# A change to a kernel

A Trainium2 kernel in raw Bass. Each change is traced through the code before it is run; then its result is given, and at the end why.

## The inputs

From the reference program:

~~~python
D_MODEL = 1024
BATCH = 1
SEQ = 256
DEPTH = 2
N_MEM = 256
D_FF = 2816
EPS = 1e-6
GLA_HEADS = 4
GLA_DK = D_MODEL // 2 // GLA_HEADS
GLA_DV = D_MODEL // GLA_HEADS
GLA_GATE_RANK = 16
GLA_GATE_TAU = 16.0
GLA_CHUNK = 64
MLA_HEADS = 8
MLA_Q_RANK = 384
MLA_KV_RANK = 256
MLA_NOPE = 128
MLA_ROPE = 64
MLA_DV = 128
ROPE_BASE = 10000.0
Q_BLOCK = 128
MEM_HEADS = 4
MEM_DH = 128
MEM_Q_WIDTH = MEM_HEADS * MEM_DH
MIX_WIDTH = D_MODEL + MEM_Q_WIDTH
GLA_WIDTHS = (GLA_HEADS * GLA_DK, GLA_HEADS * GLA_DK, GLA_HEADS * GLA_DV,
              GLA_GATE_RANK, GLA_HEADS * GLA_DV, MEM_Q_WIDTH)
GLA_IN = sum(GLA_WIDTHS)
GLA_SPLITS = tuple(int(c) for c in np.cumsum(GLA_WIDTHS)[:-1])
MLA_WIDTHS = (MLA_Q_RANK, MLA_KV_RANK, MLA_ROPE, MEM_Q_WIDTH)
MLA_IN = sum(MLA_WIDTHS)
MLA_SPLITS = tuple(int(c) for c in np.cumsum(MLA_WIDTHS)[:-1])
N_GLA = (DEPTH + 1) // 2
N_MLA = DEPTH // 2
RET_HEADS = 4
RET_QK_DIM = 128
RET_V_DIM = 256
MLSTM_HEADS = 4
MLSTM_QK_DIM = 128
def setup_inputs(seed=0):
    out = dict(first_inputs(seed))
    for name, value in second_inputs(seed + 1).items():
        if name != "x":
            out[name + "_2"] = value
    return out
def setup_inputs(seed=0):
    import zlib
    import numpy as np
    out = dict(_drawn_inputs(seed))
    spreads = {}
    factors = {'ffn1_norm': 3.849,
     'ffn2_norm': 5.106,
     'mix_norm': 2.693,
     'mem_norm': 8.0,
     'memq_norm': 8.0,
     'memk_norm': 8.0,
     'gla_b_alpha': 2.801,
     'gla_out_norm': 5.767,
     'mla_q_norm': 8.0,
     'mla_kv_norm': 8.0,
     'mla_qn_norm': 8.0,
     'mla_qr_norm': 8.0,
     'mla_kn_norm': 8.0,
     'mla_kr_norm': 8.0,
     'b_merge_2': 8.0,
     'conv_b_2': 8.0,
     'ret_norm_g_2': 26.29,
     'mlstm_norm_g_2': 190.991}
    for name, (base, spread) in spreads.items():
        noise = np.random.default_rng([zlib.crc32(name.encode()), seed]).standard_normal(out[name].shape)
        drawn = base * np.exp(spread * noise) if base else spread * noise
        out[name] = __import__('jax').numpy.asarray(drawn.astype(out[name].dtype))
    for name, factor in factors.items():
        out[name] = (out[name] * factor).astype(out[name].dtype)
    return out
~~~

## The kernel

This version passes the check below. Parts that the changes do not touch are left out, as marked.

~~~python
from contextlib import ExitStack
import numpy as np
import concourse.bass as bass
from concourse import mybir
F32 = mybir.dt.float32
F32R = mybir.dt.float32r
BF16 = mybir.dt.bfloat16
U32 = mybir.dt.uint32
ACT = mybir.ActivationFunctionType
ALU = mybir.AluOpType
AX_X = mybir.AxisListType.X
P = 128
T = 256
D = 1024
DT = D // P
FF = 2816
FPAIRS = FF // 256
SLOT = 2048
# ... lines 19 to 25 stand in the diff
GLA_C = 64
GLA_TAU = 16.0
LAYERS = 2
DEEP_ALPHA = (2 * LAYERS) ** 0.25
NEG = -3.0e38
FFN_SLOTS = 3 * FPAIRS
GLA_IN_SLOTS = 1 + 10 + 4
MEM_SLOTS = 2 + 2
MLA_IN_SLOTS = 5
MLA_UP_SLOTS = 3 + 1 + 1
WOUT_SLOTS = 6
PROJ_SLOTS = 4
IN2_SLOTS = 4 + 1 + 4 * 7
PAIRS2 = IN2_SLOTS - 1
_n = [0]
# ... lines 41 to 51 left out
FFN_END = {3: B2, 4: B2 + LAYER2_SLOTS, 5: B2 + 2 * LAYER2_SLOTS}
assert SLOTS % RING == 0 and LAYER2_SLOTS % RING == 0 and B2 % RING == 0
PARAMS = {}
# ... lines 55 to 59 left out
NPARAM = sum(w for _, w in PARAMS.values())
# ... lines 61 to 80 left out
def build(nc, d_slots, d_x, d_mem, d_params, d_params2, d_consts, d_lngb, d_out):
    with ExitStack() as ctx:
# ... lines 83 to 87 left out
        whi = sb("whi", [P, RING, SLOT], F32R)
        wlo = sb("wlo", [P, RING, SLOT], F32R)
# ... lines 90 to 94 left out
        params = sb("params", [P, NPARAM])
# ... lines 96 to 104 left out
        ps = ctx.enter_context(nc.psum_tensor("ps", [P, 8, 512], F32))
# ... lines 106 to 108 left out
        def par(name, i=0):
            o, _ = PARAMS[name]
            return params[:, o + i:o + i + 1]
# ... lines 112 to 138 left out
        loaded = sem("loaded")
        raw_full = [sem(f"raw_full{j}") for j in range(RING)]
        hi_ready, lo_ready, slot_used = sem("hi_ready"), sem("lo_ready"), sem("slot_used")
# ... lines 142 to 144 left out
        ffn_mul, ffn_hh, ffn_hl = sem("ffn_mul"), sem("ffn_hh"), sem("ffn_hl")
        fin_hi, fin_lo, fin_step, fin_sq = sem("fin_hi"), sem("fin_lo"), sem("fin_step"), sem("fin_sq")
        first_sq, first_add = sem("first_sq"), sem("first_add")
        piece_full = [[sem(f"piece{c}_{i}") for i in range(PIECES - 1)] + [raw_full[c]] for c in range(3)]
        x_full = [sem(f"x_full{i}") for i in range(PIECES)]
# ... lines 150 to 172 left out
        down_half, out_half = sem("down_half"), sem("out_half")
        ln_sum, ln_stats, ln_mean, ln_rstd, ln_centred = (
            sem("ln_sum"), sem("ln_stats"), sem("ln_mean"), sem("ln_rstd"), sem("ln_centred"))
# ... lines 176 to 184 left out
        def act_hi(act, c, r=0):
# ... lines 186 to 189 left out
            act.activation(whi[:, j], raw[:, j], ACT.Copy).then_inc(hi_ready, 1)
        def dve_lo(dve, c, r=0):
            j = c % RING
            dve.wait_ge(hi_ready, c + 1 + 3 * r)
            dve.tensor_tensor(wlo[:, j], raw[:, j], whi[:, j].bitcast(F32), ALU.subtract).then_inc(lo_ready, 1)
        PIECE = SLOT // PIECES
        def act_piece_hi(act, c, i):
            act.wait_ge(piece_full[c][i], 16)
            w = slice(i * PIECE, (i + 1) * PIECE)
            act.activation(whi[:, c, w], raw[:, c, w], ACT.Copy).then_inc(hi_ready if i == PIECES - 1 else piece_hi, 1)
        def dve_piece_lo(dve, c, i):
            if i == PIECES - 1:
                dve.wait_ge(hi_ready, c + 1)
            else:
                dve.wait_ge(piece_hi, (PIECES - 1) * c + i + 1)
            w = slice(i * PIECE, (i + 1) * PIECE)
            dve.tensor_tensor(wlo[:, c, w], raw[:, c, w], whi[:, c, w].bitcast(F32), ALU.subtract)\
                .then_inc(lo_ready if i == PIECES - 1 else piece_lo, 1)
        def pe_piece(pe, c, k):
            i, part = divmod(k, DT // PIECES)
            if part == 0:
                if i == PIECES - 1:
                    pe.wait_ge(lo_ready, c + 1)
                else:
                    pe.wait_ge(piece_lo, (PIECES - 1) * c + i + 1)
        def pe_weight(pe, out, j, o, hi, lo, start, stop, n=P):
            pe.matmul(out, whi[:, j, o:o + n], hi, start=start, stop=False, skip_group_check=True)
            pe.matmul(out, whi[:, j, o:o + n], lo, start=False, stop=False, skip_group_check=True)
            return pe.matmul(out, wlo[:, j, o:o + n], hi, start=False, stop=stop, skip_group_check=True)
# ... lines 219 to 231 left out
        def pe_pairs_first(pe, outs, js, ready_hi, ready_lo):
            blocks = [(out[:, m * T:(m + 1) * T], j, m * P) for out, j in zip(outs, js) for m in range(2)]
            for k in range(DT):
                ready_hi(k)
                for b, (out, j, o) in enumerate(blocks):
                    w = slice(k * 256 + o, k * 256 + o + P)
                    pe.matmul(out, whi[:, j, w], in_hi[:, k], start=(k == 0 and b % 2 == 0), stop=False,
                              skip_group_check=True)
                    pe.matmul(out, wlo[:, j, w], in_hi[:, k], start=False, stop=False, skip_group_check=True)
                ready_lo(k)
                for b, (out, j, o) in enumerate(blocks):
                    w = slice(k * 256 + o, k * 256 + o + P)
                    last = pe.matmul(out, whi[:, j, w], in_lo[:, k], start=False, stop=False, skip_group_check=True)
                    if k == DT - 1 and b % 2:
                        last.then_inc(slot_used, 1)
        def pe_pair_tok(pe, out, j, at=range(DT)):
            for t in range(2):
                o = out[:, t * 256:(t + 1) * 256]
                for k in range(DT):
                    w_hi, w_lo = whi[:, j, k * 256:(k + 1) * 256], wlo[:, j, k * 256:(k + 1) * 256]
# ... lines 252 to 256 left out
        def pe_acc_last(pe, j, hi, lo):
            for b in range(4):
                for m in (2 * b, 2 * b + 1):
                    for kk in range(2):
                        last = pe_weight(pe, acc[:, m], j, kk * D + m * P, hi(kk), lo(kk), False, False)
                last.then_inc(acc_bank if b < 3 else slot_used, 1)
        def pe_acc_slot(pe, j, hi, lo, first=False):
            for kk in range(2):
                for m in range(DT):
                    last = pe_weight(pe, acc[:, m], j, kk * D + m * P, hi(kk), lo(kk),
                                     first and kk == 0 and m % 2 == 0, False)
            return last
        def act_split(act, src, hi):
            act.activation(hi, src, ACT.Copy).then_inc(split_hi, 1)
        def dve_split(dve, n, src, hi, lo):
            dve.wait_ge(split_hi, n + 1)
            dve.tensor_tensor(lo, src, hi.bitcast(F32), ALU.subtract).then_inc(split_lo, 1)
# ... lines 274 to 283 left out
        def pe_rms(pe, n, plan, mat=None, squares=None):
            if squares is None:
# ... lines 286 to 288 left out
            for out, tiles in plan:
                for i, t in enumerate(tiles):
                    last = pe.matmul(out, ones if mat is None else mat, t, start=(i == 0), stop=(i == len(tiles) - 1),
                                     skip_group_check=True)
            last.then_inc(rms_pe, 1)
        SQUARE_STEPS = 7
        def pool_squares(pool, n, ready, src, sq, step, done):
            first = n * (SQUARE_STEPS - 1)
            for i in range(4):
# ... lines 298 to 301 left out
                if i:
                    pool.wait_ge(step, first + 2 * i)
                    pool.tensor_tensor(sq[:, 0:2], sq[:, 0:2], v, ALU.add).then_inc(done if i == 3 else step, 1)
# ... lines 305 to 311 left out
        h_hi = sb("h_hi", [P, 2, T], F32R)
        h_lo = sb("h_lo", [P, 2, T], F32R)
        LASTF = FPAIRS - 1
        last_hi, last_lo = in_hi[:, 8:10], in_lo[:, 8:10]
# ... lines 316 to 322 left out
        def pe_ffn(pe, f, c, r3, parts=None, between=None):
# ... lines 324 to 333 left out
            def down(i, s, i3, hi, lo, first=False):
                pe.wait_ge(lo_ready, c + s + 1 + 3 * r3 + 3 * i3)
                pe.wait_ge(ffn_hl, fb + i + 1)
                pe_acc_slot(pe, (c + s) % RING, lambda kk: hi[:, kk], lambda kk: lo[:, kk], first).then_inc(slot_used, 1)
            if is_first(f):
                def ready(k):
                    pe_piece(pe, 0, k)
                    pe.wait_ge(fin_lo, k + 1)
                pe_pair_first(pe, gate0_ps, 0, range(DT), ready).then_inc(slot_used, 1)
                pe_pair_first(pe, up0_ps, 1, range(DT), lambda k: pe_piece(pe, 1, k)).then_inc(slot_used, 1)
            else:
                hi_part, lo_part = parts or (lambda k: pe.wait_ge(fin_hi, DT * f + k + 1),
                                             lambda k: pe.wait_ge(fin_lo, DT * f + k + 1))
                pe.wait_ge(lo_ready, c + 2 + 3 * r3)
                pe_pairs_first(pe, (gate0_ps, up0_ps), (c % RING, (c + 1) % RING), hi_part, lo_part)
            if parts is None:
                pe.wait_ge(fin_sq, f + 1)
                for k in range(2):
                    last = pe.matmul(ffn_sums, ones, sq_ffn[:, k], start=(k == 0), stop=(k == 1), skip_group_check=True)
# ... lines 353 to 358 left out
            down(0, 4, 0, h_hi, h_lo, True)
            peel = PEEL if is_first(f) else 0
            for i in range(1, 1 + peel):
# ... lines 362 to 365 left out
                down(i, 4, i, h_hi, h_lo)
            with pe.Fori(1 + peel, LASTF) as i:
                gate(i + 1, 2, i, gate_ps)
                up(i + 1, 3, i, up_ps)
                down(i, 4, i, h_hi, h_lo)
            pe.wait_ge(lo_ready, c + FFN_SLOTS + 3 * r3)
            pe.wait_ge(ffn_hl, fb + FPAIRS)
            pe_acc_last(pe, (c + FFN_SLOTS - 1) % RING, lambda kk: last_hi[:, kk], lambda kk: last_lo[:, kk])
        x_tok = x[:, :, :].rearrange("p a b -> p (a b)").rearrange("p (t h n) -> p t h n", t=2, h=2)
# ... lines 375 to 388 left out
        def pe_turn_y(pe, m, t):
            for h in range(2):
                pe.wait_ge(y_done, 4 * m + 2 * t + h + 1)
                for k in range(4):
                    last = pe.transpose(turn_bank(m, t, h)[:, k * P:(k + 1) * P], x_tok[:, t, h, k * P:(k + 1) * P], ident)
# ... lines 394 to 399 left out
        def dve_tok_lo(dve, m, t):
            for h in range(2):
                k, a = slice(4 * h, 4 * h + 4), slice(t * P, (t + 1) * P)
# ... lines 403 to 405 left out
        def pe_tok_half(pe, out, w_hi, w_lo, t, m=None, pause=None, then=None):
            a, o = slice(t * P, (t + 1) * P), out[:, t * 256:(t + 1) * 256]
            for g in range(2):
                if m is not None:
                    pe.wait_ge(tok_hi, 4 * m + 2 * t + g + 1)
                for k in range(4 * g, 4 * g + 4):
                    if k == pause:
                        then()
                    w = slice(k * 256, k * 256 + 256)
                    pe.matmul(o, in_hi[:, k, a], w_hi[:, w], start=(k == 0), stop=False, skip_group_check=True)
                    pe.matmul(o, in_hi[:, k, a], w_lo[:, w], start=False, stop=False, skip_group_check=True)
                if m is not None:
                    pe.wait_ge(tok_lo, 4 * m + 2 * t + g + 1)
                for k in range(4 * g, 4 * g + 4):
                    w = slice(k * 256, k * 256 + 256)
                    last = pe.matmul(o, in_lo[:, k, a], w_hi[:, w], start=False, stop=(k == DT - 1), skip_group_check=True)
            return last
        def pe_first_pair(pe, outs, m):
            w = [(first_hi(u), first_lo(u)) for u in range(2)]
            pe_tok_half(pe, outs[0], *w[0], 0, m)
            pe_tok_half(pe, outs[1], *w[1], 0, None, 6, lambda: pe_turn_y(pe, m, 1))
            pe_tok_half(pe, outs[0], *w[0], 1, m).then_inc(slot_used, 1)
            pe_tok_half(pe, outs[1], *w[1], 1).then_inc(slot_used, 1)
        def pe_down_part(pe, j, hi, lo, t, h, first=False):
            o, a = ps[:, 2 * t + h, :], slice(t * P, (t + 1) * P)
            for kk in range(2):
                w = slice(kk * D + h * 512, kk * D + h * 512 + 512)
                pe.matmul(o, hi[:, kk, a], whi[:, j, w], start=(first and kk == 0), stop=False, skip_group_check=True)
                pe.matmul(o, hi[:, kk, a], wlo[:, j, w], start=False, stop=False, skip_group_check=True)
                last = pe.matmul(o, lo[:, kk, a], whi[:, j, w], start=False, stop=False, skip_group_check=True)
            return last
        def pe_ffn_tok(pe, f, c, m_in, m_out):
            fb = f * FPAIRS
            up0_ps, ffn_sums = ffn_banks(f)
            def gate(i, s, i3):
                pe.wait_ge(lo_ready, c + s + 1 + 3 * i3)
                pe.wait_ge(ffn_silu, fb + i)
                pe_pair(pe, gate_ps, (c + s) % RING).then_inc(slot_used, 1)
            def up(i, s, i3):
                pe.wait_ge(lo_ready, c + s + 1 + 3 * i3)
                pe.wait_ge(ffn_mul, fb + i)
                pe_pair(pe, up_ps, (c + s) % RING).then_inc(slot_used, 1)
            def down(i, s, i3, first=False):
                pe.wait_ge(lo_ready, c + s + 1 + 3 * i3)
                pe.wait_ge(ffn_hl, fb + i + 1)
                for t in range(2):
                    for h in range(2):
                        last = pe_down_part(pe, (c + s) % RING, h_hi, h_lo, t, h, first)
                last.then_inc(slot_used, 1)
            pe.wait_ge(lo_ready, c + 2)
            if m_in is None:
                pe_pairs_first(pe, (gate0_ps, up0_ps), (c % RING, (c + 1) % RING),
                               lambda k: pe.wait_ge(fin_hi, DT * f + k + 1), lambda k: pe.wait_ge(fin_lo, DT * f + k + 1))
                pe.wait_ge(fin_sq, f + 1)
                for k in range(2):
                    last = pe.matmul(ffn_sums, ones, sq_ffn[:, k], start=(k == 0), stop=(k == 1), skip_group_check=True)
# ... lines 462 to 470 left out
            else:
# ... lines 472 to 474 left out
                for kk in range(2):
                    for t in range(2):
                        last = pe.transpose(ps[:, 3, kk * T + t * P:kk * T + (t + 1) * P],
                                            hidden[:, t * 256 + kk * P:t * 256 + (kk + 1) * P], ident)
                last.then_inc(h_turned, 1)
                up(0, 3, 0)
            down(0, 4, 0, True)
            with pe.Fori(1, LASTF - 1) as i:
                gate(i + 1, 2, i)
                up(i + 1, 3, i)
                down(i, 4, i)
            gate(LASTF, 2, LASTF - 1)
            up(LASTF, 3, LASTF - 1)
            s9, s10 = c + FFN_SLOTS - 2, c + FFN_SLOTS - 1
            pe.wait_ge(lo_ready, s9 + 1)
            pe.wait_ge(ffn_hl, fb + LASTF)
            for h in range(2):
                pe_down_part(pe, s9 % RING, h_hi, h_lo, 0, h)
            pe.wait_ge(lo_ready, s10 + 1)
            pe.wait_ge(ffn_hl, fb + LASTF + 1)
            for h in range(2):
                pe_down_part(pe, s10 % RING, last_hi, last_lo, 0, h).then_inc(down_half, 1)
            for h in range(2):
                last = pe_down_part(pe, s9 % RING, h_hi, h_lo, 1, h)
            last.then_inc(slot_used, 1)
# ... lines 500 to 506 stand in the diff
            else:
                dve.wait_ge(down_half, 3 * (f - 3) + 2 * t + h + 1)
        def act_ffn_in_tile(act, gain, k):
            act.activation(in_hi[:, k], x[:, k], ACT.Copy, scale=par(gain, k)).then_inc(fin_hi, 1)
        def act_ffn_in(act, gain, tiles):
            for k in range(DT):
                tiles(act, k)
                act_ffn_in_tile(act, gain, k)
        def dve_ffn_in(dve, f, gain, k):
            dve.wait_ge(fin_hi, DT * f + k + 1)
            dve.scalar_tensor_tensor(in_lo[:, k], x[:, k], par(gain, k), in_hi[:, k].bitcast(F32), ALU.mult, ALU.subtract)\
                .then_inc(fin_lo, 1)
        def pool_ffn_in(pool, f, tiles):
            pool_squares(pool, f - 1, lambda k: tiles(pool, k), x, sq_ffn, fin_step, fin_sq)
# ... lines 521 to 523 left out
        def dve_first_sum(dve):
            dve.wait_ge(first_sq, 1)
            for i in range(1, 4):
# ... lines 527 to 529 left out
                dve.tensor_tensor(sq_ffn[:, 0:2], sq_ffn[:, 0:2], sq_ffn[:, 2 * i:2 * i + 2], ALU.add)\
                    .then_inc(first_add if i < 3 else fin_sq, 1)
        def act_ffn(act, f, c, r3, normed, after_first=None, then=None):
# ... lines 533 to 541 left out
            def hidden_hi(i, used, hi):
                act.wait_ge(ffn_mul, fb + i + 1)
                if used is not None:
                    act.wait_ge(slot_used, used + c + 3 * r3)
                act.activation(flat(hi), hidden, ACT.Copy).then_inc(ffn_hh, 1)
            if is_first(f):
                act_first_squares(act)
                for i in range(PIECES):
# ... lines 550 to 553 left out
            if normed:
                act_log_exp(act)
                act.wait_ge(fin_sums, f + 1)
                act.activation(stat[:, :], ffn_banks(f)[1], ACT.Ln, scale=1.0 / D, bias=eps[:, 0:1]).then_inc(fin_log, 1)
# ... lines 558 to 561 left out
            if normed:
                hidden_hi(0, None, h_hi)
            else:
                act.wait_ge(h_turned, f - 3)
                act.activation(flat(h_hi), ps[:, 3, :], ACT.Copy).then_inc(ffn_hh, 1)
            peel = PEEL if is_first(f) else 0
            def round(i):
# ... lines 569 to 571 left out
                hidden_hi(i, 2 + 3 * i, h_hi)
# ... lines 573 to 575 left out
            if after_first is not None:
# ... lines 577 to 581 left out
            if f in (3, 4):
                act_first_hi(act, FFN_END[f], 0)
            hidden_hi(LASTF, None, last_hi)
            if then is not None:
                then(act)
            if f in (3, 4):
                act_first_hi(act, FFN_END[f] + 1, 1)
# ... lines 589 to 591 left out
        def dve_ffn(dve, f, c, r3, normed, before_last=None, then=None):
# ... lines 593 to 600 left out
            def mul(i, up_slots, src=up_ps):
# ... lines 602 to 606 left out
                dve.wait_ge(ffn_hl, fb + i)
                dve.tensor_tensor(hidden, silu_t, src, ALU.mult).then_inc(ffn_mul, 1)
            def hidden_lo(i, hi, lo):
                dve.wait_ge(ffn_hh, fb + i + 1)
                src = ps[:, 3, :] if isinstance(i, int) and i == 0 and not normed else hidden
                dve.tensor_tensor(flat(lo), src, flat(hi).bitcast(F32), ALU.subtract).then_inc(ffn_hl, 1)
            if is_first(f):
                dve_first_sum(dve)
                for i in range(PIECES):
# ... lines 616 to 624 left out
            hidden_lo(0, h_hi, h_lo)
            with dve.Fori(1, LASTF) as i:
# ... lines 627 to 630 left out
                hidden_lo(i, h_hi, h_lo)
                dve_lo(dve, c + 4, r3 + i)
            if before_last is not None:
# ... lines 634 to 637 left out
            hidden_lo(LASTF, last_hi, last_lo)
            if then is not None:
                then(dve)
            if f in (3, 4):
                dve_first_lo(dve, FFN_END[f], 0)
# ... lines 643 to 645 left out
        def dve_add(dve, i, slots, scale, then=None):
            for k in range(DT):
# ... lines 648 to 651 left out
                dve.scalar_tensor_tensor(x[:, k], acc[:, k], scale, x[:, k], ALU.mult, ALU.add).then_inc(x_done, 1)
                if then is not None and k:
                    then(k - 1)
            if then is not None:
# ... lines 656 to 671 left out
        def pe_scores(pe, n, b, products):
            for h in range(ATT_HEADS[n]):
                for t in range(2):
                    pairs = products(h, t)
                    for i, (q, k) in enumerate(pairs):
                        last = pe.matmul(att_tile(n, att_ps(n, b), t)[:, h], q, k[:, 0:att_keys(n, t)], start=(i == 0),
                                         stop=(i == len(pairs) - 1), skip_group_check=True)
# ... lines 679 to 688 left out
        def pe_attend(pe, n, b, probs_t, value):
            out, src = banks(b, ATT_HEADS[n] // 2, ATT_HEADS[n], T), att_view(n, probs_t)
            pe.wait_ge(att_act[n], AA("copied"))
            for h in range(ATT_HEADS[n]):
                pe.matmul(out[:, h], value(h, 0), src[:, h, 0:T], start=True, stop=False, skip_group_check=True)
                o = out[:, h, P:T] if n in ATT_MLA else out[:, h]
                last = pe.matmul(o, value(h, 1), src[:, h, T:], start=False, stop=True, skip_group_check=True)
            last.then_inc(att_pe[n], 1)
        def dve_att_max(dve, n, b, probs):
# ... lines 698 to 700 left out
            if n in ATT_MLA:
                dve.tensor_tensor(att_view(n, probs), src, bcast(const("causal"), ATT_HEADS[n]), ALU.add).then_inc(att_masked, 1)
# ... lines 703 to 734 left out
        def dve_att_parts(dve, n, sp, b, k0, at, m):
            dve_split(dve, sp, banks(b, ATT_HEADS[n] // 2, ATT_HEADS[n], T)[:, k0:k0 + m], in_hi[:, at:at + m], in_lo[:, at:at + m])
        def pe_out_part(pe, c, i, at, kk, ms):
            j = (c + i) % RING
            if kk == 0:
                pe.wait_ge(lo_ready, c + i + 1)
            a_hi, a_lo = in_hi[:, at[2 * i + kk]], in_lo[:, at[2 * i + kk]]
            for m in ms:
                last = pe_weight(pe, acc[:, m], j, kk * D + m * P, a_hi, a_lo, i == 0 and kk == 0 and m % 2 == 0, False)
            return last
        def pe_out_last(pe, c, at):
            i = WOUT_SLOTS - 1
            pe.wait_ge(lo_ready, c + i + 1)
            pe_acc_last(pe, (c + i) % RING, lambda kk: in_hi[:, at[2 * i + kk]], lambda kk: in_lo[:, at[2 * i + kk]])
        def pe_out(pe, c, i, at):
            pe.wait_ge(lo_ready, c + i + 1)
            pe_acc_slot(pe, (c + i) % RING, lambda kk: in_hi[:, at[2 * i + kk]], lambda kk: in_lo[:, at[2 * i + kk]])\
# ... lines 752 to 771 left out
        def pe_mem_sums(pe):
            pe.wait_ge(mem_sq_done, 1)
            pe.wait_ge(fin_log, 1)
            for k in range(2):
                last = pe.matmul(mem_sums, ones, mem_sq[:, k], start=(k == 0), stop=(k == 1), skip_group_check=True)
            last.then_inc(mem_sums_done, 1)
        def act_mem_factor(act):
            act_log_exp(act)
            act.wait_ge(mem_sums_done, 1)
            act.activation(stat_mem[:, :], mem_sums, ACT.Ln, scale=1.0 / D, bias=eps[:, 0:1]).then_inc(mem_log, 1)
# ... lines 782 to 805 left out
        def act_mem(act, c, n, e):
# ... lines 807 to 820 left out
            act_rms_factor(act, RMS_MIX[n], sums_main, stat[:, :], D)
# ... lines 822 to 834 left out
        def pool_mix_squares(pool, n):
            pool.wait_ge(mix_sq, 4 * n + 1)
            for i in range(1, 4):
# ... lines 838 to 840 left out
                pool.tensor_tensor(sq_main[:, 0:2], sq_main[:, 0:2], sq_main[:, 2 * i:2 * i + 2], ALU.add)\
# ... lines 842 to 897 left out
        def pe_gla(pe):
# ... lines 899 to 915 left out
            for h in range(HEADS):
                last = pe.matmul(z_ps[:, h], w_alpha[:, h * P:(h + 1) * P], g_low,
                                 start=True, stop=True, skip_group_check=True)
# ... lines 919 to 926 left out
            for h in range(HEADS):
                q0 = h * T
                for t in (1, 0):
                    pe.matmul(ps[:, h, (1 - t) * P:(2 - t) * P], g_ke[:, q0 + t * P:q0 + (t + 1) * P],
                              g_qe[:, q0 + t * P:q0 + (t + 1) * P], start=True, stop=True, skip_group_check=True)
                qi = lambda n: g_qi[:, q0 + n * GLA_C:q0 + (n + 1) * GLA_C]
                pe.matmul(ps[:, h, 256:320], g_k1[:, q0:q0 + P], qi(1), start=True, stop=True, skip_group_check=True)
                pe.matmul(ps[:, h, 320:384], g_k2[:, h], qi(2), start=True, stop=True, skip_group_check=True)
                pe.matmul(ps[:, h, 384:448], g_k3[:, h], qi(3), start=True, stop=True, skip_group_check=True)
                last = pe.matmul(ps[:, h, 448:512], g_k1[:, q0 + P:q0 + 2 * P], qi(3), start=True, stop=True,
                                 skip_group_check=True)
# ... lines 938 to 941 left out
            for h in range(HEADS):
                v = lambda t: g_v[:, t, h * 256:(h + 1) * 256]
                pe.matmul(gla_out(0, h), g_sc[:, h, P:2 * P], v(0), start=True, stop=True, skip_group_check=True)
                pe.matmul(gla_out(1, h), g_sc[:, h, 2 * P:384], v(0), start=True, stop=False, skip_group_check=True)
                last = pe.matmul(gla_out(1, h), g_sc[:, h, 0:P], v(1), start=False, stop=True, skip_group_check=True)
# ... lines 947 to 956 left out
            def out(i, ms):
                for kk in range(2):
                    last = pe_out_part(pe, L0_OUT, i, GLA_OUT_AT, kk, ms)
# ... lines 960 to 1059 left out
        def dve_gla(dve):
# ... lines 1061 to 1067 left out
            for h in range(HEADS):
                last = dve.tensor_scalar(g_z[:, h * T:(h + 1) * T], z_ps[:, h], par("b_alpha", h), None, ALU.add)
# ... lines 1070 to 1074 left out
            dve.tensor_tensor_scan(g_b, const("chunk_scan"), g_z, 0.0, ALU.mult, ALU.add).then_inc(gla_dve, 1)
# ... lines 1076 to 1127 left out
            for t in range(2):
                for h in range(HEADS):
                    last = dve.bn_stats(g_parts[:, 4 * t + h], gla_out(t, h))
# ... lines 1131 to 1138 left out
            dve.tensor_tensor(g_ms[:, :], g_ms[:, :], g_mv[:, :, 1], ALU.add).then_inc(gla_ms, 1)
            lo(13)
            def gated(h):
                dve.wait_ge(evicted, E_IN[0] + S_R + h)
                w = slice(h * 256, (h + 1) * 256)
# ... lines 1144 to 1212 left out
        def pe_mla(pe):
# ... lines 1214 to 1226 left out
            def latent_sums(out, group):
                k0, n, _, dim = group
                for k in range(n):
                    last = pe.matmul(out, ones_half if dim == 64 else ones, m_lat_sq[:, k0 + k], start=(k == 0),
                                     stop=(k == n - 1), skip_group_check=True)
                return last
            c = L1_UP
            def chunk(i):
# ... lines 1235 to 1240 left out
                if i in TOK:
                    places = KV_AT if i < 2 else CQ_AT
                    for t in range(2):
                        o, a = out[:, t * 512:(t + 1) * 512], slice(t * P, (t + 1) * P)
                        for k, at in enumerate(places):
                            first = k * 1024 + 512 * i if i < 2 else k * 512
                            w = slice(first, first + 512)
                            pe.matmul(o, in_hi[:, at, a], whi[:, j, w], start=(k == 0), stop=False)
                            pe.matmul(o, in_hi[:, at, a], wlo[:, j, w], start=False, stop=False)
                            last = pe.matmul(o, in_lo[:, at, a], whi[:, j, w], start=False, stop=(k == len(places) - 1))
# ... lines 1251 to 1255 left out
                else:
                    a = slice((i - 5) * P, (i - 4) * P)
                    for half in range(2):
                        o = out[:, half * 512:half * 512 + 512]
                        for k, at in enumerate(KV_AT):
                            w = slice(k * 1024 + half * 512, k * 1024 + half * 512 + 512)
                            pe.matmul(o, in_hi[:, at, a], whi[:, j, w], start=(k == 0), stop=False)
                            pe.matmul(o, in_hi[:, at, a], wlo[:, j, w], start=False, stop=False)
                            last = pe.matmul(o, in_lo[:, at, a], whi[:, j, w], start=False, stop=(k == 1))
# ... lines 1265 to 1295 left out
            def out(i, kk, ms=range(DT)):
                if kk == 0:
                    pe.wait_ge(split_lo, SPLIT_MEMO[1] + i + 1)
                return pe_out_part(pe, L1_OUT, i, MLA_OUT_AT, kk, ms)
# ... lines 1300 to 1464 left out
        def dve_mla(dve):
# ... lines 1466 to 1472 left out
            def reduce(i):
                dve.wait_ge(mla_sq, i + 1)
                dve.tensor_reduce(tok_ms[:, TOK.index(i)], m_sq[i % 2].rearrange("p (g f) -> p g f", f=P), AX_X, ALU.add)\
# ... lines 1476 to 1517 left out
            for i in range(2):
                r = slice(64 * i, 64 * i + 64)
                last = dve.tensor_tensor(m_kr2[r, i], m_kr[r], m_kr_t[r], ALU.add)
# ... lines 1521 to 1541 left out
            dve.tensor_tensor(m_qr, m_qr, m_qr_t, ALU.add).then_inc(mla_dve, 1)
# ... lines 1543 to 1566 left out
        def pe_scores2(pe, q, k):
            for h in range(HEADS):
                pe.matmul(ps[:, h, 0:P], k[:, h, P:T], q[:, h, P:T], start=True, stop=True, skip_group_check=True)
                last = pe.matmul(ps[:, h, P:384], k[:, h, 0:P], q[:, h, :], start=True, stop=True, skip_group_check=True)
# ... lines 1571 to 1573 left out
        def pe_values2(pe, v, sums=None):
            def both(t, h, w, first, done, tk):
                last = pe.matmul(head_out(t, h), w, v[:, tk, h * 256:(h + 1) * 256], start=first, stop=done,
                                 skip_group_check=True)
                if sums is not None:
                    last = pe.matmul(sums(t, h), w, ones[:, 0:1], start=first, stop=done, skip_group_check=True)
# ... lines 1580 to 1588 left out
        def dve_head_stats(dve, n, rd=None):
            for t in range(2):
                for h in range(HEADS):
                    last = dve.bn_stats(hn_parts[:, 4 * t + h], head_out(t, h))
# ... lines 1593 to 1598 left out
            if rd is None:
# ... lines 1600 to 1609 left out
        def dve_head_shift(dve, n, rd=None):
            dve.wait_ge(hn_r, n + 1)
            if rd is None:
# ... lines 1613 to 1640 left out
        def dve_head_lo(dve, n, sp, gain, k0, m, at):
            dve.wait_ge(split_hi, sp + 1)
# ... lines 1643 to 1646 left out
        LN_SUMS = 12
        ln_parts6 = sb("ln_parts6", [P, 2, 24])
# ... lines 1649 to 1653 left out
        def dve_ln_add(dve, l, i, v, new, t, part):
            dve.scalar_tensor_tensor(v, v, DEEP_ALPHA, new, ALU.mult, ALU.add).then_inc(ln_sum, 1)
            dve.wait_ge(ln_sum, LN_SUMS * l + i)
            dve.bn_stats(ln_parts6[:, t, 6 * part:6 * part + 6], v).then_inc(ln_stats, 1)
# ... lines 1658 to 1663 left out
        def dve_ln_tok(dve, l, which, t, stats, parts):
            q = 4 * l + 2 * which + t
            dve.wait_ge(ln_stats, LN_SUMS * l + stats)
            dve.bn_aggr(ln_mv[:, t], ln_parts6[:, t, 0:6 * parts]).then_inc(ln_mean, 1)
            dve.wait_ge(ln_mean, q + 1)
            dve.wait_ge(gb_loaded[which], 16 * (l + 1))
            g, b = gains[which][:, 0], gains[which][:, 1]
            for h in range(2):
                v = x_tok[:, t, h]
                dve.scalar_tensor_tensor(v, v, ln_mv[:, t, 0:1], g[:, h], ALU.subtract, ALU.mult).then_inc(ln_centred, 1)
            dve.wait_ge(ln_rstd, q + 1)
            for h in range(2):
                v = x_tok[:, t, h]
                dve.wait_ge(ln_centred, 2 * q + h + 1)
                dve.scalar_tensor_tensor(v, v, ln_r[:, t:t + 1], b[:, h], ALU.mult, ALU.add).then_inc(y_done, 1)
# ... lines 1679 to 1697 left out
        def dve_entry(dve, t, h):
            wait_down(dve, 3, t, h)
            dve.wait_ge(x_tok_set, 1)
            v = x_tok[:, t, h]
            dve.scalar_tensor_tensor(v, ps[:, 2 * t + h, :], 0.5, v, ALU.mult, ALU.add).then_inc(y_done, 1)
        def dve_ln2_add(dve, l, t, h):
            wait_down(dve, l + 4, t, h)
            dve_ln_add(dve, l, 9 + 2 * t + h, x_tok[:, t, h], ps[:, 2 * t + h, :], t, h)
        def layer2_pe(pe, l):
            r3 = l * (LAYER2_SLOTS // RING)
            er = l * PAIRS2
            sp = SPLIT_B2 + l * SPLITS2
# ... lines 1710 to 1733 left out
            for i, row in enumerate((ROW_A, ROW_E)):
                for t in range(2):
                    o = 256 + 8 * i + 4 * t
                    last = pe.matmul(ps[:, 7, o:o + 4], rows[0:4, row, t * P:(t + 1) * P], ident[0:4, 0:4],
                                     start=True, stop=True, skip_group_check=True)
# ... lines 1739 to 1765 left out
            def parts(at):
                def ready(k):
                    if k in at:
                        pe.wait_ge(split_lo, sp + at[k])
# ... lines 1770 to 1781 left out
            for k in range(DT):
                ready(k)
                w = slice(k * 256, k * 256 + 256)
                for t in range(2):
                    o, a = ps[:, 0, t * 256:(t + 1) * 256], slice(t * P, (t + 1) * P)
                    pe.matmul(o, in_hi[:, k, a], whi[:, c % RING, w], start=(k == 0 and t == 0), stop=False,
                              skip_group_check=True)
                    pe.matmul(o, in_hi[:, k, a], wlo[:, c % RING, w], start=False, stop=False, skip_group_check=True)
                    last = pe.matmul(o, in_lo[:, k, a], whi[:, c % RING, w], start=False, stop=False, skip_group_check=True)
            last.then_inc(slot_used, 1)
            def out_tile(i, t, pause=None, then=None):
                pe.wait_ge(lo_ready, c + i + 1)
                j = (c + i) % RING
                return pe_tok_half(pe, ps[:, out_bank(i, t), :], whi[:, j], wlo[:, j], t, None, pause, then)
# ... lines 1796 to 1799 left out
            pe.wait_ge(ln_sum, LN_SUMS * l + 4)
# ... lines 1801 to 1803 left out
        def layer2_act(act, l):
# ... lines 1805 to 1812 left out
            def hi(s):
                act_hi(act, B2 + s + 2, r3)
            def copy(s, out, func=ACT.Copy):
                hi(s)
# ... lines 1817 to 1819 left out
            def copy_turned(s):
                hi(s)
                used(s)
                p = slice(2 * (s - S_RQK), 2 * (s - S_RQK) + 2)
# ... lines 1824 to 1826 left out
            def merge_gate(s, out, i):
                used(s)
                for m in range(2):
                    last = act.activation(out[:, 2 * i + m], pair(bank2(s))[:, m], ACT.Sigmoid,
                                          bias=par2(l, "b_merge", (8 if out is gate_b else 0) + 2 * i + m))
# ... lines 1832 to 1840 left out
            hi(0)
# ... lines 1842 to 1849 left out
            hi(S_GATES)
# ... lines 1851 to 1887 left out
            hi(S_GA)
# ... lines 1889 to 1891 left out
            hi(S_GA + 1)
            act_head_norm(act, n + 1, l_o)
            merge_gate(S_GA + 1, gate_a, 1)
            for i in range(2, 4):
                hi(S_GA + i)
                merge_gate(S_GA + i, gate_a, i)
            for i in range(3):
                hi(S_GB + i)
                merge_gate(S_GB + i, gate_b, i)
            act_head_hi(act, n, ret_gain, 0, 4, 8)
            hi(S_GB + 3)
# ... lines 1903 to 1941 left out
        def layer2_dve(dve, l):
# ... lines 1943 to 1945 left out
            sp = SPLIT_B2 + l * SPLITS2
            def lo(s):
                dve_lo(dve, B2 + s + 2, r3)
            def turn(p):
# ... lines 1950 to 1954 left out
                dve.tensor_tensor(v, v, w, ALU.add).then_inc(ret_dve, 1)
            def conv(g):
                dve.wait_ge(evicted, E_B2 + pair2(S_MQK) + g + 1 + er)
                for d in range(4):
                    if d:
                        dve.wait_ge(ml_dve, LD(f"conv{g}_{d - 1}", l))
                    for m in (2 * g, 2 * g + 1):
# ... lines 1962 to 1964 left out
                        else:
                            last = dve.scalar_tensor_tensor(l_c[:, m, d:T], l_qk[:, m, 0:T - d], w, l_c[:, m, d:T],
                                                            ALU.mult, ALU.add)
# ... lines 1968 to 1976 left out
            else:
                dve_ln2_add(dve, l - 1, 1, 0)
                dve_tok_lo(dve, 2 * l, 0)
                dve_ln2_add(dve, l - 1, 1, 1)
                dve_ln_tok(dve, l - 1, 1, 1, 12, 2)
# ... lines 1982 to 1992 left out
            dve.tensor_tensor_scan(rows[0:4, ROW_B], ones_row, rows[0:4, ROW_F], 0.0,
                                   ALU.mult, ALU.add).then_inc(ml_dve, 1)
# ... lines 1995 to 2062 left out
            dve_head_lo(dve, n, sp, ret_gain, 0, 4, 8)
            lo(32)
            dve_head_lo(dve, n, sp + 1, ret_gain, 4, 2, 0)
            dve_head_lo(dve, n, sp + 2, ret_gain, 6, 2, 2)
# ... lines 2067 to 2071 left out
            def mix(i):
# ... lines 2073 to 2077 left out
                dve.tensor_tensor(v, v, w, ALU.add).then_inc(mix_dve, 1)
            def mix_lo(i):
                k = slice(2 * i, 2 * i + 2)
                dve_split(dve, sp + 6 + i, gate_a[:, k], in_hi[:, k], in_lo[:, k])
            OUT_ORDER = ((0, 0), (0, 1), (1, 0), (1, 1), (2, 0), (3, 0), (2, 1), (3, 1))
            def out(i, t):
# ... lines 2084 to 2087 left out
                v = x_tok[:, t, i // 2, (i % 2) * 256:(i % 2 + 1) * 256]
                dve_ln_add(dve, l, OUT_ORDER.index((i, t)) + 1, v, ps[:, out_bank(i, t), t * 256:(t + 1) * 256], t, i)
            dve_lo(dve, B2_RET + 2, r3)
            dve_head_lo(dve, n + 1, sp + 3, ml_gain, 0, 4, 4)
# ... lines 2092 to 2097 left out
            dve_head_lo(dve, n + 1, sp + 4, ml_gain, 4, 2, 8)
            dve_head_lo(dve, n + 1, sp + 5, ml_gain, 6, 2, 10)
# ... lines 2100 to 2117 left out
            out(1, 0)
            out(1, 1)
            dve_first_lo(dve, B2_FFN + 1 + 3 * r3, 1)
            out(2, 0)
            out(3, 0)
            dve_ln_tok(dve, l, 0, 0, 6, 4)
            out(2, 1)
            dve_tok_lo(dve, 2 * l + 1, 0)
            out(3, 1)
            dve_ln_tok(dve, l, 0, 1, 8, 4)
            dve_tok_lo(dve, 2 * l + 1, 1)
            dve_ffn(dve, l + 4, B2_FFN, r3, False)
            for h in range(2):
                dve_ln2_add(dve, l, 0, h)
            dve_ln_tok(dve, l, 1, 0, 10, 2)
# ... lines 2133 to 2141 stand in the diff
            pool.dma_start(m_dram[l], rows[0:4, ROW_M, :]).then_inc(m_stored, 16)
            pool.wait_ge(m_stored, 16 * (l + 1))
            pool.dma_start(m_all, m_dram[l].rearrange("h t -> (h t)").unsqueeze(0).to_broadcast([P, HEADS * T])
                           .rearrange("p (h t) -> p h t", h=HEADS)).then_inc(m_loaded, 16)
            pool.wait_ge(ml_dve, LD("gated", l))
            pool.dma_start(gains[0].rearrange("p a b c -> p (a b c)"), d_lngb[2 * l]).then_inc(gb_loaded[0], 16)
            pool.wait_ge(split_lo, sp + 10)
            pool.dma_start(gains[1].rearrange("p a b c -> p (a b c)"), d_lngb[2 * l + 1]).then_inc(gb_loaded[1], 16)
        block = ctx.enter_context(nc.Block())
        STAGES = ((L0_FFN1, L0_MEM, L0_FFN2, L0_OUT), (L1_FFN1, L1_MEM, L1_FFN2, L1_OUT))
        X_BEFORE = (0, 1, 2, 4)
        def x_tile(f):
            def wait(engine, k):
                if f == 0:
                    if k == 0:
                        engine.wait_ge(loaded, 32)
                else:
                    engine.wait_ge(x_done, DT * X_BEFORE[f] + k + 1)
# ... lines 2160 to 2174 stand in the diff
            sp.dma_start(consts[:, P:], d_consts[0][:, P:]).then_inc(consts_loaded, 16)
            sp.dma_start(params2[:, :], d_params2).then_inc(consts_loaded, 16)
            with sp.Fori(2, SLOTS // RING) as i:
                for j in range(RING):
                    sp.wait_ge(lo_ready, 3 * i + (j - 2))
                    sp.dma_start(raw[:, j], d_slots[bass.ds(3 * i + j, 1)].rearrange("a p n -> p (a n)"))\
                        .then_inc(raw_full[j], 16)
            out = d_out.rearrange("(t p) n -> p t n", p=P)
            y = x[:, :, :].rearrange("p a b -> p (a b)").rearrange("p (t n) -> p t n", t=2)
            last = 4 * 2 * LAYERS
            sp.wait_ge(y_done, last + 2)
            sp.dma_start(out[:, 0], y[:, 0]).then_inc(stored, 16)
            for h in range(2):
                sp.wait_ge(y_done, last + 3 + h)
                sp.dma_start(out[:, 1, 512 * h:512 * h + 512], y[:, 1, 512 * h:512 * h + 512]).then_inc(stored, 16)
# ... lines 2190 to 2196 stand in the diff
            pool_ffn_in(pool, 1, x_tile(1))
            pool_ffn_in(pool, 2, x_tile(2))
            pool.wait_ge(x_done, 3 * DT)
            pool.dma_start(mem, d_mem.rearrange("(k p) t -> p k t", p=P)).then_inc(mem_loaded, 16)
            pool_mix_squares(pool, 1)
            pool_ffn_in(pool, 3, x_tile(3))
            pool.wait_ge(x_done, 5 * DT)
            pool.dma_start(consts[:, NCOMMON:], d_consts[1, :, NCOMMON:]).then_inc(consts2_loaded, 16)
            for l in range(LAYERS):
                layer2_pool(pool, l)
        @block.scalar
        def _(act):
# ... lines 2209 to 2214 stand in the diff
            for i in range(PIECES):
                act_piece_hi(act, 0, i)
                act.wait_ge(x_full[i], 16)
                for k in range(i * DT // PIECES, (i + 1) * DT // PIECES):
                    act_ffn_in_tile(act, "ffn1_norm0", k)
            for i in range(PIECES):
                act_piece_hi(act, 1, i)
            for n, (f1, m, f2, out) in enumerate(STAGES):
                if n:
                    act_ffn_in(act, f"ffn1_norm{n}", x_tile(2 * n))
                act_ffn(act, 2 * n, f1, 0, True, act_mem_factor if n == 0 else None,
                        then=lambda e: act_mem_hi(e, n))
                act_mem(act, m, n, E_MEM[n])
                if n == 0:
                    act_gla(act)
# ... lines 2230 to 2238 left out
        def _(dve):
# ... lines 2240 to 2245 left out
            dve.wait_ge(loaded, 16)
            for i in range(PIECES):
                dve_piece_lo(dve, 0, i)
                dve.wait_ge(x_full[i], 16)
                for k in range(i * DT // PIECES, (i + 1) * DT // PIECES):
                    dve_ffn_in(dve, 0, "ffn1_norm0", k)
            for i in range(PIECES):
                dve_piece_lo(dve, 1, i)
            for n, (f1, m, f2, out) in enumerate(STAGES):
# ... lines 2255 to 2266 left out
                else:
                    dve_entry(dve, 0, 0)
                    dve_entry(dve, 0, 1)
                    dve_first_lo(dve, FFN_END[3] + 1, 1)
# ... lines 2271 to 2274 left out
        def _(pe):
            pe.wait_ge(consts_set, 3)
            for _ in range(WARM):
                pe.matmul(gate_ps, zeros[:, 0:P], zeros[:, :], start=True, stop=True, skip_group_check=True)
# ... lines 2279 to 2320 left out
    before = (i[:, None] <= i[None]).astype(f)
# ... lines 2322 to 2345 left out
def kernel(**inputs):
# ... lines 2347 to 2395 left out
    params = np.concatenate([_columns(vectors[name]) for name in PARAMS], axis=1)
# ... lines 2397 to 2410 left out
    arrays = {"slots": np.stack(slots), "x_t": np.ascontiguousarray(a["x"][0].T), "mem_t": np.ascontiguousarray(a["mem"][0].T),
              "params": np.ascontiguousarray(params), "params2": np.ascontiguousarray(params2), "consts": consts,
# ... lines 2413 to 2415 left out
    args.append(nc.dram_tensor("y", (T, D), F32, kind="ExternalOutput").ap())
# ... lines 2417 to 2419 left out
~~~

## The check

Each version is built for the chip and then run in the instruction-level simulator with its race detector on. The run must end, and the outputs must be finite and agree with the reference within bounds. A version can fail by a data race, a semaphore race, a deadlock, NaN or inf, wrong values, a read of memory that it has not written, or a refusal by the build. The simulator fills memory that was never written with NaN and refuses most reads of bytes that still belong to an earlier tile.

## Change 1, to the kernel above

~~~diff
--- before.py
+++ after.py
@@ -19,7 +19,7 @@
 RING = 3
 WARM = 12
 PIECES = 4
-PEEL = 2
+PEEL = 5
 HEADS = 4
 EPS = 1e-6
 LN_EPS = 1e-5
@@ -500,7 +500,18 @@
             pe_down_part(pe, s10 % RING, last_hi, last_lo, 1, 0).then_inc(down_half, 1)
             if m_out is not None:
                 pe_turn_y(pe, m_out, 0)
-            pe_down_part(pe, s10 % RING, last_hi, last_lo, 1, 1).then_inc(slot_used, 1)
+            if m_out is None and f == 5:
+                for q in range(2):
+                    o = ps[:, 3, q * 256:(q + 1) * 256]
+                    for kk in range(2):
+                        w = slice(kk * D + 512 + q * 256, kk * D + 768 + q * 256)
+                        pe.matmul(o, last_hi[:, kk, P:T], whi[:, s10 % RING, w], start=False, stop=False, skip_group_check=True)
+                        pe.matmul(o, last_hi[:, kk, P:T], wlo[:, s10 % RING, w], start=False, stop=False, skip_group_check=True)
+                        last = pe.matmul(o, last_lo[:, kk, P:T], whi[:, s10 % RING, w], start=False, stop=False,
+                                         skip_group_check=True)
+                    last.then_inc(slot_used if q else down_half, 1)
+            else:
+                pe_down_part(pe, s10 % RING, last_hi, last_lo, 1, 1).then_inc(slot_used, 1)
         def wait_down(dve, f, t, h):
             if t == 1 and h == 1:
                 dve.wait_ge(slot_used, FFN_END[f])
@@ -2133,9 +2144,14 @@
             if l < LAYERS - 1:
                 dve_first_lo(dve, FFN_END[l + 4] + 1, 1)
             else:
-                for h in range(2):
-                    dve_ln2_add(dve, l, 1, h)
-                dve_ln_tok(dve, l, 1, 1, 12, 2)
+                for q in range(4):
+                    if q == 3:
+                        dve.wait_ge(slot_used, FFN_END[l + 4])
+                    else:
+                        dve.wait_ge(down_half, 3 * (l + 1) + (3, 3, 4)[q])
+                    v = x_tok[:, 1, q // 2, (q % 2) * 256:(q % 2 + 1) * 256]
+                    dve_ln_add(dve, l, 11 + q, v, ps[:, 2 + q // 2, (q % 2) * 256:(q % 2 + 1) * 256], 1, q)
+                dve_ln_tok(dve, l, 1, 1, 14, 4)
         def layer2_pool(pool, l):
             sp = SPLIT_B2 + l * SPLITS2
             pool.wait_ge(ml_dve, LD("m", l))
@@ -2160,15 +2176,12 @@
             return wait
         @block.sync
         def _(sp):
-            sp.dma_start(params[:, :], d_params).then_inc(loaded, 16)
             for c in range(3):
                 for i in range(PIECES):
                     w = slice(i * PIECE, (i + 1) * PIECE)
                     sp.dma_start(raw[:, c, w], d_slots[c][:, w]).then_inc(piece_full[c][i], 16)
-                    if c == 0:
-                        n = DT // PIECES
-                        sp.dma_start(x[:, i * n:(i + 1) * n, :],
-                                     d_x[i * n * P:(i + 1) * n * P].rearrange("(k p) t -> p k t", p=P)).then_inc(x_full[i], 16)
+                    if c == 0 and i == 0:
+                        sp.dma_start(params[:, :], d_params).then_inc(loaded, 16)
             for j in range(RING):
                 sp.wait_ge(lo_ready, 1 + j)
                 sp.dma_start(raw[:, j], d_slots[RING + j]).then_inc(raw_full[j], 16)
@@ -2190,7 +2203,7 @@
             sp.wait_ge(stored, 48)
         @block.gpsimd
         def _(pool):
-            pool.wait_ge(fin_lo, DT)
+            pool.wait_ge(ffn_hl, 2)
             pool.dma_start(mem, d_mem.rearrange("(k p) t -> p k t", p=P)).then_inc(mem_loaded, 16)
             pool_mem_squares(pool)
             pool_mix_squares(pool, 0)
@@ -2209,6 +2222,10 @@
             def act_x_tok(e):
                 e.wait_ge(x_turned, 1)
                 e.activation(x[:, :, :].rearrange("p a b -> p (a b)"), banks(0, 4, 2048), ACT.Copy).then_inc(x_tok_set, 1)
+            for i in range(PIECES):
+                n = DT // PIECES
+                act.dma_start(x[:, i * n:(i + 1) * n, :],
+                              d_x[i * n * P:(i + 1) * n * P].rearrange("(k p) t -> p k t", p=P)).then_inc(x_full[i], 16)
             act.wait_ge(consts_set, 3)
             act.activation(stat[:, 0:1], eps[:, 0:1], ACT.Copy)
             act.wait_ge(loaded, 16)
~~~

### Trace

1. Hunks, in order.
 - `PEEL` 2 to 5: the count of unrolled pairs in `pe_ffn` and `act_ffn` where `is_first(f)`.
 - `pe_ffn_tok`: for `m_out is None and f == 5`, the last half part (t=1, h=1, bank 3) becomes two 256-column quarters; the first increments `down_half`, the second `slot_used`.
 - `layer2_dve`, last layer: two `dve_ln2_add` calls become four `dve_ln_add` calls on 256 columns, reading banks 2 and 3; `dve_ln_tok` gets (14, 4) for (12, 2).
 - `sp`: the params DMA moves behind the first piece of slot 0; the x DMAs leave this queue.
 - `pool`: the wait before the `mem` load becomes `ffn_hl` >= 2.
 - `act`: the four x DMAs are issued at the head of this queue, with `x_full[i]`.

2. `PEEL`. `FPAIRS` = 11 and `LASTF` = 10. The PE takes i=0, then `range(1, 6)` = 1..5, then `Fori(6, 10)` = 6..9, then the last pair. Together that is 0..10, each once. ACT reads the same constant, and the DVE loop `Fori(1, LASTF)` does not use it. The semaphore values are formulas in i, so they stay put. The body at lines 362 to 365 and the place of `between` are left out.

3. Pool wait. Could `ffn_hl` >= 2 close a cycle through the memory sums? The second `ffn_hl` increment is `hidden_lo` for i=1, which needs `hidden_hi(1)` and `mul(1)`. `act_mem_factor`, passed as `after_first`, waits for `mem_sums_done`, which needs `mem_sq_done` from the pool. In `act_ffn` the `after_first` block is printed behind `peel` and `def round(i)`, with lines 573 to 575 between them. If the peeled rounds are run there, i=1 precedes the wait on ACT. Those lines and the PE's `between` are left out, so nothing printed forms a cycle. For the `mem` bytes themselves, `ffn_hl` >= 2 follows the first gate product, whose `ready(k)` waits `fin_lo, k + 1` up to 8; the old order is therefore implied by the new wait.

4. The x and params DMAs. Who reads x first? ACT has `act.wait_ge(x_full[i], 16)` ahead of tiles 2i and 2i+1, and the DVE has the same wait ahead of `dve_ffn_in`. Each piece has its own semaphore, brought to 16 by one DMA, so issue order between queues does not matter. x is then new memory with no earlier user printed. Params are read by `par(...)` behind `act.wait_ge(loaded, 16)` and `dve.wait_ge(loaded, 16)`; the params DMA still gives that 16. The slices are two 128-row blocks per piece, the same shapes as before. A plain DMA from ACT is legal, since the Trainium skill's DMA page makes both SP and ACT hardware-generated issuers. These moves close.

5. Quarter arithmetic on PE. The old part used `w = kk * D + h * 512`, 512 wide, with h=1. The new w is kk*1024 + 512 + q*256 to kk*1024 + 768 + q*256: for q=0, kk=0 that is 512:768; for q=1, kk=1 it is 1792:2048, the end of the slot. The output is `ps[:, 3, q*256:(q+1)*256]`, and the moving width matches. `P:T` is t=1. No `start` flag is set, so the sums add onto what earlier parts wrote. Values are right.

6. Semaphore counts. `down_half` gets 3 per call for f=3, 4, so 6 stand before f=5. Within f=5: h=0 and h=1 of t=0 give 7 and 8, part (1,0) gives 9, quarter q=0 gives 10. The DVE with l=1 waits 3*2 + (3, 3, 4)[q] = 9, 9, 10. The last quarter waits `slot_used` at `FFN_END[5]`, still one increment for slot s10. All of these are reachable.

7. LayerNorm counts. `dve_ln_add` gets i = 11 + q = 11..14 with l=1, so it waits `ln_sum` >= 12 + 11..14 = 23..26, one per increment. `ln_parts6` is [P, 2, 24]; q=3 writes 18:24, which fits, and `bn_aggr` over 0:24 reads four pieces of equal size. `dve_ln_tok` waits `ln_stats` >= 26, the full total. No later layer uses these counts. `y_done` keeps its increments.

8. PSUM order between PE and DVE. Which access to bank 3 is ordered? For q=0 and q=1 the DVE reads `ps[:, 2, ...]` after `down_half` 9. The PE's last write to bank 2 is part (1,0), which gave that 9, so bank 2 is quiet.
 For q=2 the DVE waits only for `down_half` >= 10 and then runs `scalar_tensor_tensor` on `ps[:, 2 + q // 2, 0:256]`, bank 3 on all 128 partitions. The PE gives 10 on its last matmul of quarter 0, then goes straight on, with no wait, to the six matmuls of quarter 1 into `ps[:, 3, 256:512]`: the same bank and all four quadrants. Only `slot_used` at `FFN_END[5]` tells that these have ended, and the DVE waits for it at q == 3.

9. Does something else order the two? Between q=1 and q=2 the DVE waits only on its own `ln_sum` and on `down_half`. The earlier `dve_ln_tok(dve, l, 1, 0, 10, 2)` delays it, but a delay gives no order. The PE has no wait on a DVE semaphore between the quarters. Disjoint columns do not help: the Trainium skill's PSUM page says a TensorE write and a VectorE read in one bank and quadrant collide even at disjoint columns, and tells authors to guard by bank and quadrant. The older code kept to this: `wait_down` released (1,1) only after all of bank 3, and `pe_acc_last` increments `acc_bank` once both m tiles of a bank are done.

10. Weighing. The DMA moves, the counts, the column slices and the statistics all close. The pool wait and the peeled bodies rest on omitted lines but show no cycle. The one fault is the split of bank 3: quarter 1's PE writes and the DVE read of quarter 0 share a bank with no edge between them. Physical overlap depends on how late the DVE comes, but the missing order is there on every schedule. The forecast is a PSUM bank conflict reported as a data race at the end of layer 1.

Verdict before the run: it fails with a data race (chance of passing: 12 in 100).

### Result

The version failed with a data race.

~~~text
PsumBankConflict: PSUM bank conflict (core 0): DVE READ(ps) and the earlier PE WRITE(ps) both use PSUM bank 3, partitions 0-31, and nothing orders them: the earlier instruction is PE instruction #15539 and engine DVE is only synchronized with PE instructions through #15533.
Prior Instruction I-14730 :  PE Matmult out=[dt.float32@ps_set+1792:[[4096, 128], [1, 256]]] in=[dt.float32r@whi_set+5888:[[6144, 128], [1, 256]], dt.float32r@in_lo_set+2432:[[3072, 128], [1, 128]]] start_tensor_calc=False stop_tensor_calc=False tile_size=(128, 128) tile_position=(0, 0)  update:S[slot_used]++1
Current Instruction I-3698 : DVE TensorScalarPtr wait:S[down_half]>=10 out=[dt.float32@x_set+1536:[[2048, 128], [1, 256]]] in=[dt.float32@x_set+1536:[[2048, 128], [1, 256]], 1.4142135623730951, dt.float32@ps_set+1536:[[4096, 128], [1, 256]]] op0=AluOpType.mult reverse0=False op1=AluOpType.add reverse1=False apply_transpose=False is_tensor_scalar_addr=False is_scalar_tensor_tensor=True is_tensor_tensor_scan=False negate_second_output=False  update:S[ln_sum]++1
~~~

## Trying a fix

Step 8 found it: DVE I-3698, waiting `down_half` >= 10, reads `ps` bank 3 at +1536. PE #15539 (I-14730), which increments `slot_used`, writes +1792 in that bank. DVE knows PE only through #15533, six matmuls earlier. q == 2 must await the whole bank.

~~~diff
--- before.py
+++ after.py
@@ -2146,5 +2146,5 @@
             else:
                 for q in range(4):
-                    if q == 3:
+                    if q >= 2:
                         dve.wait_ge(slot_used, FFN_END[l + 4])
                     else:
~~~

Both bank 3 reads now wait for `slot_used` at `FFN_END[5]`, given by quarter 1's last matmul, so no PE write remains unordered. Bank 2 keeps its wait for 9, and the four quarter sums stay. The tenth `down_half` increment loses its waiter, which is harmless. No PE wait is added, so no cycle arises. The remaining risk is wrong output from the peeled rounds or the new statistics count. Chance of passing: 92 in 100.

The patched version passed the check.

The run confirms the fault: no bank conflict is left, and the outputs agree in the simulator; the patched version was not run on a chip. The patch cures it. It gives up the first quarter's early read, so bank 3's add no longer overlaps quarter 1's matmuls. Another place is the PE, with a wait for `ln_sum` >= 25 before quarter 1, which also forgoes that overlap and was not run. No run tested the peel or the DMA moves alone.

## Why change 1 failed

The rule that decides the case, in the message and in the Trainium skill's PSUM page, is that accesses of two engines to PSUM must be ordered by bank and quadrant, not by columns. Before the change, `wait_down` released bank 3 only at `FFN_END[f]`, after every write.

A chip would be exposed too: that page reports `PSUM_COLLISION` and wrong data for a PE write meeting a VectorE read, disjoint columns included. Whether they overlap depends on timing (not run).

The trace in hindsight. The forecast was right. Steps 8 and 9 decided it, and both hold.

Recounted, these hold as well: `down_half` 7, 8, 9, 10; `ln_sum` waits 23 to 26; column slices 512:768 and 1792:2048; PE rounds 1 to 5, then 6 to 9.

Steps 2 and 3 rested on left-out lines, the peeled body and `between`. The patched version keeps `PEEL = 5`, the pool wait on `ffn_hl` and the moved DMAs, so in the simulator these together raise no deadlock or race. The trace named no second fault, and the run showed none.

To carry over. When a PSUM result is handed over in column pieces so that another engine can start early, check that the producer has no later write to the same bank and quadrant that is unordered with the consumer's read, since disjoint columns give no protection.
